# A change to a kernel

A Trainium2 kernel in raw Bass. Each change is traced through the code before it is run; then its result is given, and at the end why.

## The inputs

From the reference program:

~~~python
D_MODEL = 1024
BATCH = 1
SEQ = 256
DEPTH = 2
N_HEADS = 16
HEAD_DIM = D_MODEL // N_HEADS
D_FF = ((8 * D_MODEL // 3 + 127) // 128) * 128
CONV_WIDTH = 3
CHUNK = 64
Q_BLOCK = 128
N_A_LAYERS = DEPTH // 2
N_B_LAYERS = DEPTH - N_A_LAYERS
RMS_EPS = 1e-6
FORGET_BIAS = 3.0
N_MIXERS = 2
N_ATTN_LAYERS = (DEPTH + 1) // 2
N_REC_LAYERS = DEPTH // 2
HEAD_DIM_2 = 64
N_HEADS_2 = D_MODEL // HEAD_DIM_2
N_KV_HEADS = 2
GROUP = N_HEADS_2 // N_KV_HEADS
ATTN_WIDTH = N_HEADS_2 * HEAD_DIM_2
KV_WIDTH = N_KV_HEADS * HEAD_DIM_2
ATTN_IN = 2 * ATTN_WIDTH + 2 * KV_WIDTH
WINDOW = 128
ATTN_BLOCK = 128
ROPE_THETA = 500000.0
ROPE_DIM = HEAD_DIM_2 // 4
REC_HEADS = 8
REC_KEY_DIM = 128
REC_VALUE_DIM = D_MODEL // REC_HEADS
FORGET_DIM = REC_HEADS * REC_KEY_DIM
REC_WIDTH = REC_HEADS * REC_VALUE_DIM
REC_IN = 2 * FORGET_DIM + 2 * REC_WIDTH
REC_CHUNK = 32
NORM_EPS = 1e-6
_drawn_inputs = setup_inputs
def setup_inputs(seed=0):
    out = dict(first_inputs(seed))
    for name, value in second_inputs(seed + 1).items():
        if name != "x":
            out[name + "_2"] = value
    return out
def setup_inputs(seed=0):
    import zlib
    import numpy as np
    out = dict(_drawn_inputs(seed))
    spreads = {}
    factors = {'pre_norm_w_2': 3.141,
     'post_norm_w_2': 4.831,
     'attn_sinks_2': 5.254,
     'rec_lb_logits_2': 2.802,
     'rec_gnorm_w_2': 27.207,
     'attn_b_out_2': 8.0}
    for name, (base, spread) in spreads.items():
        noise = np.random.default_rng([zlib.crc32(name.encode()), seed]).standard_normal(out[name].shape)
        drawn = base * np.exp(spread * noise) if base else spread * noise
        out[name] = __import__('jax').numpy.asarray(drawn.astype(out[name].dtype))
    for name, factor in factors.items():
        out[name] = (out[name] * factor).astype(out[name].dtype)
    return out
~~~

## The kernel

This version passes the check below. Parts that the changes do not touch are left out, as marked.

~~~python
from contextlib import ExitStack
import numpy as np
import concourse.bass as bass
from concourse import mybir
F32 = mybir.dt.float32
F32R = mybir.dt.float32r
BF16 = mybir.dt.bfloat16
I32 = mybir.dt.int32
I8 = mybir.dt.int8
ALU = mybir.AluOpType
ACT = mybir.ActivationFunctionType
AX = mybir.AxisListType
P = 128
# ... lines 14 to 17 left out
H = 16
F2 = 48
DH = D // H
FF = 2816
NJ = FF // 256
# ... lines 23 to 31 left out
HL = 3
# ... lines 33 to 39 left out
U0, E0 = {}, {}
# ... lines 41 to 43 left out
    U0[_name], E0[_name] = _u, len(V_FREED)
# ... lines 45 to 60 left out
def build(nc, stream, pvec, post_g, x_in, wf, bf, b_in, b_out, sinks, gnorm, pos, out):
    with ExitStack() as ctx:
        def sb(name, shape, dt=F32):
            return ctx.enter_context(nc.sbuf_tensor(name, shape, dt))
        def sem(name):
            return ctx.enter_context(nc.semaphore(name))
# ... lines 67 to 81 left out
        ident = sb("ident", [P, P])
# ... lines 83 to 104 left out
        mx = sb("mx", [P, 2, H, 2])
        sums = sb("sums", [P, 2, H, 2])
        esink = sb("esink", [P, H, 2])
        rsum = sb("rsum", [P, 2, H, 2])
        lbv = sb("lbv", [P, 5, KT])
        rst = sb("rst", [P, 6, TT * REC_H])
        psC = ctx.enter_context(nc.psum_tensor("psC", [P, 4, 512], F32))
        psD = ctx.enter_context(nc.psum_tensor("psD", [P, 4, 512], F32))
        psD_rows = psD[:, :, :].rearrange("p (t b) n -> p t (b n)", t=TT)
        raw_loaded = [sem(f"raw_loaded{i}") for i in range(RAW)]
        hi_done = sem("hi_done")
        lo_done = sem("lo_done")
        unit_done = sem("unit_done")
        chunk_freed_v = sem("chunk_freed_v")
        chunk_freed_s = sem("chunk_freed_s")
        x_loaded = [sem(f"x_loaded{i}") for i in range(TT)]
        pv_loaded = sem("pv_loaded")
        small_loaded = sem("small_loaded")
        gbc_loaded = sem("gbc_loaded")
        bias_loaded = sem("bias_loaded")
        ident_made = sem("ident_made")
        consts_pool = sem("consts_pool")
        consts_act = sem("consts_act")
        consts_dve = sem("consts_dve")
        act_step = sem("act_step")
        dve_step = sem("dve_step")
        pool_step = sem("pool_step")
        norm_ss = sem("norm_ss")
        norm_half = sem("norm_half")
        norm_guess = sem("norm_guess")
        row_scale = sem("row_scale")
        diag_made = sem("diag_made")
        scale_spread = sem("scale_spread")
        scale_copied = sem("scale_copied")
        raw_kept = sem("raw_kept")
        rows_done = sem("rows_done")
        xT_turned = sem("xT_turned")
        xT_hi_done = sem("xT_hi_done")
# ... lines 143 to 149 stand in the diff
        rope = {n: sem(f"rope_{n}") for n in ("arg", "sin", "z", "silu", "applied", "q_turned", "q_copied", "k_turned", "k_copied")}
        ffn = [{n: sem(f"ffn{i}_{n}") for n in ("scaled", "centre", "tap1", "gate", "up", "gelu", "g", "g_hi", "g_lo")} for i in range(2)]
        rec = {n: sem(f"rec_{n}") for n in ("v1", "s1", "silu", "ready", "kdiff", "qdiff", "kexp", "qexp", "kx", "qx", "level", "cross", "crossed",
                                            "picked", "o", "osq", "oss", "oguess", "gated", "turned", "ohi", "olo")}
        stored = sem("stored")
        block = ctx.enter_context(nc.Block())
        def region(at, n):
            return arena[:, at:at + n]
        st_abs = [region(384 * i, 384) for i in range(2)]
# ... lines 159 to 166 stand in the diff
        wf_hi, wf_lo = (a[:, 4:6, :].rearrange("p k t -> p (k t)")[:, 0:KT * F2].rearrange("p (k n) -> p k n", k=KT)
                        for a in (oT_hi, oT_lo))
# ... lines 169 to 172 left out
        cv = region(0, 2048).rearrange("p (b g a t) -> p b g a t", b=2, g=2, a=2)
        ge = region(2048, 1024).rearrange("p (b n) -> p b n", b=2)
        gf = region(3072, 512)
        xs = region(3584, 1024).rearrange("p (g a t) -> p g a t", g=2, a=2)
        qk_tok = region(2304, 2304).rearrange("p (t w) -> p t w", t=TT)
        kdup = region(4608, 512).rearrange("p (t g r d) -> p t g r d", t=TT, g=2, r=2)
        rtmp = region(5120, 1152).rearrange("p (i n d) -> p i n d", i=4, d=ROPE_HALF)
        bin_bc = region(6272, 1280)
        bout_bc = region(7552, 1024)
        ysb = region(8576, 2048).rearrange("p (t n) -> p t n", t=TT)
        gated_t = region(10624, 512).rearrange("p (b n) -> p b n", b=2)
        cum = region(0, 2048)
        kk = region(2048, 2048)
        X = [region(4096, 2048), region(6144, 2048)]
        sc_diag = region(8192, 2048)
        sc_cross = region(10240, 1024)
# ... lines 189 to 195 left out
        def bank(e, b):
            return psC[:, 2 * (e % 2) + b, :]
        def unit_hi(u):
            return w_hi[:, u % HL, :]
        def unit_lo(u):
            return w_lo[:, u % HL, :]
        def rows_wait(i, tt, c):
            if i in (1, 3):
                done = 2 * tt + c + 1
                return (rows_done, ROWS0[i] + done) if done < 4 else (unit_done, U0_END[i])
            if c == 0:
                return unit_done, U0_END[i] - 2
# ... lines 208 to 237 left out
        def _(pool):
            nc.gpsimd.memset(ident[:, :], 0.0).then_inc(pool_step, 1)
# ... lines 240 to 262 left out
            def keep(view, op, fill, base, pattern, mult):
                return nc.gpsimd.affine_select(out=view, in_=view, compare_op=op, fill=fill, base=base,
                                               pattern=pattern, channel_multiplier=mult)
            keep(ident_b[:, :], ALU.not_equal, 1.0, 0, [[-1, P]], 1).then_inc(consts_pool, 1)
            keep(mask_level[:, 0, :], ALU.not_equal, 1.0, 0, [[-1, P]], 1).then_inc(consts_pool, 1)
            keep(neg_tri[:, :], ALU.is_ge, 0.0, 0, [[-1, P]], 1).then_inc(consts_pool, 1)
            for a in (0, 256):
                keep(mask_stick[:, a:a + P], ALU.is_gt, NEG, 0, [[1, P]], -1).then_inc(consts_pool, 1)
                keep(mask_causal[:, a:a + P], ALU.is_ge, NEG, 0, [[-1, P]], 1).then_inc(consts_pool, 1)
                keep(mask_window[:, a:a + P], ALU.is_ge, NEG, 0, [[-1, P]], 1).then_inc(consts_pool, 1)
            keep(mask_window[:, P:2 * P], ALU.is_gt, NEG, 0, [[1, P]], -1).then_inc(consts_pool, 1)
            for base in (0, -32):
                keep(sel, ALU.not_equal, 1.0, base, [[-1, H], [0, P]], 1).then_inc(pool_step, 1)
                done += 1
                pool.wait_ge(pool_step, done)
            for li, m in enumerate(LEVELS[:7]):
                half = level_view(mask_level[:, li + 1, :], m)[:, :, 1, :]
                keep(half, ALU.is_ge, 0.0, 0, [[-2 * m, P // (2 * m)], [0, m]], 1).then_inc(pool_step, 1)
                done += 1
            pool.wait_ge(pool_step, done)
# ... lines 283 to 288 stand in the diff
            for i in range(1, 5):
                next_gain(i)
# ... lines 291 to 294 left out
            for li, m in enumerate(LEVELS):
                c4, l4, x4, k4 = (level_view(a, m) for a in (cum, LV, X[li % 2], kk))
# ... lines 297 to 301 left out
                nc.gpsimd.tensor_tensor(l4[:, :, 0, :], ref, c4[:, :, 0, :], ALU.subtract).then_inc(rec["kdiff"], 1)
# ... lines 303 to 307 left out
        def _(act):
            steps = [0]
            def settle(ins):
                ins.then_inc(act_step, 1)
                steps[0] += 1
                act.wait_ge(act_step, steps[0])
            nsplit = [0]
            def split_hi(u, slot, raw_slot, loads, peeled):
                act.wait_ge(raw_loaded[raw_slot], 16 * loads)
                if not peeled or u >= HL:
                    act.wait_ge(unit_done, u - HL + 1)
                nc.scalar.activation(w_hi[:, slot, :], raw[:, raw_slot, :], ACT.Copy).then_inc(hi_done, 1)
            def split_to(n):
                for u in range(nsplit[0], min(n, NU)):
                    split_hi(u, u % HL, u % RAW, u // RAW + 1, True)
                nsplit[0] = max(nsplit[0], min(n, NU))
            def mean_square(n, tt, c, src, junk):
                nc.scalar.activation(junk, src, ACT.Square, scale=D ** -0.5,
                                     accum_out=st[:, n, c, tt:tt + 1]).then_inc(norm_ss, 1)
                if c:
# ... lines 328 to 330 left out
                    nc.scalar.activation(st[:, n, 6, tt:tt + 1], st[:, n, 5, tt:tt + 1], ACT.Exp, scale=-0.5).then_inc(norm_guess, 1)
            def junk(tt, c):
                return kT[:, 4 * tt:4 * tt + 4, :].rearrange("p k t -> p (k t)")[:, 512 * c:512 * c + 512]
            def pre(n, gain):
                for b in range(4):
# ... lines 336 to 341 left out
                    if n == 2 and b == 3:
                        for kept in range(4):
                            act.wait_ge(xT_lo_done, xt_base(n) + kept + 1)
                            nc.scalar.activation(hn_T[:, 2 * kept:2 * kept + 2, :].rearrange("p k t -> p (k t)"),
                                                 psC[:, xbank(n, kept), :], ACT.Copy).then_inc(raw_kept, 1)
# ... lines 347 to 350 left out
            def post(i):
                for tt in range(TT):
                    for c in range(2):
# ... lines 354 to 356 left out
                        else:
                            act.wait_ge(*rows_wait(i, tt, c))
                            src = psD[:, 2 * tt + c, :]
                        mean_square(2 * i + 1, tt, c, src, junk(tt, c))
            def chunk_wait(name, c):
                act.wait_ge(unit_done, U0[name] + 2 * c + 2)
            def evac(name, c, dst, n):
                chunk_wait(name, c)
                act.wait_ge(row_scale, TT * n + 2)
                nc.scalar.activation(dst, bank(E0[name] + c, 1), ACT.Copy, scale=st[:, 2 * n, 4, 1:2]).then_inc(chunk_freed_s, 1)
            def conv_ffn(layer):
                f, u0, e0 = ffn[layer], U0[f"ffn{layer}"], E0[f"ffn{layer}"]
                def centre(j, par):
                    for g in range(2):
                        act.wait_ge(f["scaled"], 2 * j + g + 1)
# ... lines 372 to 378 left out
                    nc.scalar.activation(ge[:, par, :], cv[:, par, 0, :, :].rearrange("p a t -> p (a t)"),
                                         ACT.Gelu_apprx_tanh).then_inc(f["gelu"], 1)
# ... lines 381 to 387 stand in the diff
                    centre(j, j % 2)
                    if j < NJ - 1:
                        split_to(u0 + 3 * j + 4)
                    gelu(j, j % 2)
                    if j < NJ - 1:
                        split_to(u0 + 3 * j + 5)
                    gate_hi(j, j % 2, True)
                for j in range(3):
                    chunk(j)
                with act.Fori(0, (NJ - 5) // 2) as i:
                    for par in range(2):
                        j = 2 * i + (3 + par)
                        def split(k):
                            first = u0 + 3 * (3 + par) + k
                            split_hi(first + 6 * i, first % HL, first % RAW, i * (6 // RAW) + (first // RAW + 1), False)
                        split(2)
                        centre(j, (3 + par) % 2)
                        split(3)
                        gelu(j, (3 + par) % 2)
                        split(4)
                        gate_hi(j, (3 + par) % 2, False)
                nsplit[0] = u0 + 3 * (NJ - 2) + 2
                for j in (NJ - 2, NJ - 1):
                    chunk(j)
# ... lines 412 to 417 stand in the diff
                            act.wait_ge(s["keep"], i - 1)
                        nc.scalar.activation(st_exp[i % 2], st_abs[i % 2], ACT.Exp, scale=-1.0).then_inc(s["exp"], 1)
                    if 0 <= i - 2 < H:
                        j = i - 2
                        act.wait_ge(s["later"], j + 1)
                        if j >= 3:
                            act.wait_ge(s["out"], j - 2)
                        nc.scalar.activation(st_prob[j % 3], psD[:, j % 4, 0:384], ACT.Exp).then_inc(s["prob"], 1)
                    if i < H:
                        act.wait_ge(s["exp"], i + 1)
                        nc.scalar.activation(st_exp[i % 2], st_exp[i % 2], ACT.Ln, bias=1.0).then_inc(s["ln"], 1)
                    if i >= 5 and (i - 4) % 2 and (i - 5) // 2 * 2 + 1 < H:
                        p = (i - 5) // 2
                        act.wait_ge(s["out"], 2 * p + 2)
# ... lines 432 to 456 stand in the diff
                        else:
                            act.wait_ge(s["out"], 2 * p + 2)
                            src = psC[:, p % 2, 0:T]
                        nc.scalar.activation(oT_hi[:, p, :], src, ACT.Copy).then_inc(s["ohi"], 1)
# ... lines 461 to 471 left out
            nc.scalar.activation(neg_tri_r[:, :], neg_tri[:, :], ACT.Copy).then_inc(consts_act, 1)
            nc.scalar.activation(neg_ones_r[:, :], neg_ones[:, :], ACT.Copy).then_inc(consts_act, 1)
            act.wait_ge(rope["arg"], 1)
            nc.scalar.activation(cosin[:, :, :, :], ang[:, 2:4, :, :], ACT.Sin).then_inc(rope["sin"], 1)
            exp_and_ln()
            split_to(U0["sb_v"] + 2)
# ... lines 478 to 484 stand in the diff
            pre(1, "ffn_pre0")
            split_to(U0["ffn0"] + 2)
            pre_stats(1)
            act.wait_ge(small_loaded, 16 * 7)
            nc.scalar.activation(wf_hi, wf_sb, ACT.Copy).then_inc(consts_act, 1)
# ... lines 490 to 498 left out
            for k in range(KT):
                act.wait_ge(raw_kept, k // 2 + 1)
                nc.scalar.activation(oT_hi[:, k, :], hn_T[:, k, :], ACT.Copy, scale=col("fox_pre", k)).then_inc(xT_hi_done, 1)
            split_to(U0["fox_v"] + 2)
            act.wait_ge(forget["bias"], 1)
            settle(nc.scalar.activation(ftmp[:, 1, :], ftmp[:, 1, :], ACT.Exp, scale=-1.0))
            nc.scalar.activation(ftmp[:, 1, :], ftmp[:, 1, :], ACT.Ln, bias=1.0).then_inc(forget["ln"], 1)
# ... lines 506 to 512 stand in the diff
            pre(3, "ffn_pre1")
            split_to(U0["ffn1"] + 2)
# ... lines 515 to 521 left out
            pre_stats(4)
            split_to(U0["at_o"] + 2)
            for k in range(KT):
# ... lines 525 to 531 stand in the diff
            pre(5, "rec_pre")
            split_to(U0["rec_f"] + 2)
            pre_stats(5)
            split_to(U0["rec_f"] + 3)
            act.wait_ge(rec["v1"], 1)
            settle(nc.scalar.activation(lbv[:, 1, :], lbv[:, 1, :], ACT.Exp, scale=-1.0))
            nc.scalar.activation(lbv[:, 1, :], lbv[:, 1, :], ACT.Ln, bias=1.0).then_inc(rec["s1"], 1)
            def log1p_exp(x, n):
                act.wait_ge(rec["v1"], n)
                settle(nc.scalar.activation(x, x, ACT.Exp, scale=-1.0))
                nc.scalar.activation(x, x, ACT.Ln, bias=1.0).then_inc(rec["s1"], 1)
            split_to(U0["rec_q"] + 2)
            log1p_exp(X[0], 2)
            split_to(U0["rec_q"] + 4)
            log1p_exp(X[1], 3)
            act.wait_ge(rec["v1"], 4)
            for k in range(KT):
                ins = nc.scalar.activation(kk[:, T * k:T * k + T], kk[:, T * k:T * k + T], ACT.Exp, bias=lbv[:, 3, k:k + 1])
# ... lines 550 to 554 left out
            def level_exps(li):
# ... lines 556 to 558 left out
                nc.scalar.activation(l4[:, :, 1, :], q4[:, :, 1, :], ACT.Exp).then_inc(rec["qexp"], 1)
                act.wait_ge(rec["kdiff"], li + 1)
                nc.scalar.activation(l4[:, :, 0, :], l4[:, :, 0, :], ACT.Exp).then_inc(rec["kexp"], 1)
# ... lines 562 to 577 left out
            for tt in range(TT):
# ... lines 579 to 581 left out
                nc.scalar.activation(X[0][:, tt * D:tt * D + D], psD_rows[:, tt, :], ACT.Square).then_inc(rec["osq"], 1)
# ... lines 583 to 585 left out
                nc.scalar.activation(rst[:, 2, r], rst[:, 1, r], ACT.Exp, scale=-0.5).then_inc(rec["oguess"], 1)
            for b in range(4):
                act.wait_ge(rec["turned"], 2 * b + 2 + KT)
                nc.scalar.activation(oT_hi[:, 2 * b:2 * b + 2, :].rearrange("p k t -> p (k t)"), psC[:, b, :], ACT.Copy).then_inc(rec["ohi"], 1)
# ... lines 590 to 592 left out
        def _(dve):
            steps = [0]
            def settle(ins):
                ins.then_inc(dve_step, 1)
                steps[0] += 1
                dve.wait_ge(dve_step, steps[0])
# ... lines 599 to 602 left out
            def split_lo(u, slot, raw_slot):
                dve.wait_ge(hi_done, u + 1)
                V.tensor_tensor(w_lo[:, slot, :], raw[:, raw_slot, :], w_hi[:, slot, :].bitcast(F32),
                                ALU.subtract).then_inc(lo_done, 1)
            def split_to(n):
                for u in range(nsplit[0], min(n, NU)):
                    split_lo(u, u % HL, u % RAW)
                nsplit[0] = max(nsplit[0], min(n, NU))
# ... lines 611 to 644 left out
            def post(i):
                n = 2 * i + 1
                dve.wait_ge(gbc_loaded, 16 * (i + 1))
                for tt in range(TT):
                    for c in range(2):
                        cols = slice(512 * c, 512 * c + 512)
                        if i == 4:
                            dve.wait_ge(*rows_wait(i, tt, c))
                            V.tensor_tensor(ysb[:, tt, cols], psD[:, 2 * tt + c, :], bout_bc[:, cols], ALU.add).then_inc(ysum, 1)
# ... lines 654 to 666 left out
            def chunk_wait(name, c):
                dve.wait_ge(unit_done, U0[name] + 2 * c + 2)
# ... lines 669 to 689 left out
            def conv_ffn(layer):
                f, u0, e0 = ffn[layer], U0[f"ffn{layer}"], E0[f"ffn{layer}"]
                def scaled(j, e, up_done):
                    dve.wait_ge(unit_done, up_done)
                    for g in range(2):
                        V.tensor_tensor(xs[:, g], along(psC[:, 2 * (e % 2) + g, :]), row_bc, ALU.mult).then_inc(f["scaled"], 1)
                def taps(j, par):
                    for g in range(2):
                        dve.wait_ge(f["centre"], 2 * j + g + 1)
                        for back, name in ((1, "tap1"), (2, "gate" if g == 0 else "up")):
# ... lines 700 to 707 left out
                def product(j, par):
                    dve.wait_ge(f["gelu"], j + 1)
                    dve.wait_ge(f["up"], j + 1)
                    V.tensor_tensor(gf, ge[:, par, :], cv[:, par, 1, :, :].rearrange("p a t -> p (a t)"),
                                    ALU.mult).then_inc(f["g"], 1)
                def gate_lo(j, par):
                    dve.wait_ge(f["g_hi"], j + 1)
                    V.tensor_tensor(gT_lo[:, par].rearrange("p a t -> p (a t)"), gf,
# ... lines 716 to 722 stand in the diff
                    product(j, j % 2)
                    if j < NJ - 1:
                        split_to(u0 + 3 * j + 5)
                    gate_lo(j, j % 2)
                for j in range(3):
                    chunk(j)
                with dve.Fori(0, (NJ - 5) // 2) as i:
                    for par in range(2):
                        j = 2 * i + (3 + par)
                        def split(k):
                            first = u0 + 3 * (3 + par) + k
                            split_lo(first + 6 * i, first % HL, first % RAW)
                        split(2)
                        scaled(j, e0 + 3 + par, u0 + 3 * j + 1)
                        taps(j, (3 + par) % 2)
                        split(3)
                        product(j, (3 + par) % 2)
                        split(4)
                        gate_lo(j, (3 + par) % 2)
                nsplit[0] = u0 + 3 * (NJ - 2) + 2
                for j in (NJ - 2, NJ - 1):
                    chunk(j)
# ... lines 745 to 750 stand in the diff
                            dve.wait_ge(s["exp"], i - 1)
                        magnitude(st_abs[i % 2], psD[:, i % 4, 0:384]).then_inc(s["abs"], 1)
                    if 0 <= i - 1 < H:
                        j = i - 1
# ... lines 755 to 765 stand in the diff
                        V.tensor_tensor(oT_lo[:, p, :], psC[:, p % 2, 0:T], oT_hi[:, p, :].bitcast(F32),
# ... lines 767 to 777 stand in the diff
                        else:
                            V.tensor_scalar(nmx[:, w, i, :], mx[:, w, i, :], -1.0, None, ALU.mult).then_inc(s["max"], 1)
                    if 0 <= i - 1 < H:
                        j = i - 1
                        dve.wait_ge(s["exp"], j + 1)
# ... lines 783 to 793 stand in the diff
                            V.tensor_tensor(gated_t[:, p % 2, :], src, zT[:, p, :], ALU.mult).then_inc(s["gated"], 1)
                            src = gated_t[:, p % 2, :]
                        dve.wait_ge(s["ohi"], p + 1)
                        V.tensor_tensor(oT_lo[:, p, :], src, oT_hi[:, p, :].bitcast(F32), ALU.subtract).then_inc(s["olo"], 1)
# ... lines 798 to 812 left out
            settle(V.tensor_scalar(ang[:, 1, :, :], ang[:, 1, :, :], MAGIC, None, ALU.subtract))
# ... lines 814 to 829 left out
                else:
                    evac_features("sb_qk", c, kT, first=2)
# ... lines 832 to 838 stand in the diff
            pre(1, "ffn_pre0")
            split_to(U0["ffn0"] + 2)
# ... lines 841 to 844 left out
            V.tensor_tensor(wf_lo, wf_sb, wf_hi.bitcast(F32), ALU.subtract).then_inc(consts_dve, 1)
# ... lines 846 to 856 left out
            for k in range(KT):
                dve.wait_ge(xT_hi_done, xt_base(2) + 4 + k + 1)
                V.scalar_tensor_tensor(oT_lo[:, k, :], hn_T[:, k, :], col("fox_pre", k), oT_hi[:, k, :].bitcast(F32),
                                       ALU.mult, ALU.subtract).then_inc(xT_lo_done, 1)
            dve.wait_ge(forget["product"], 1)
            settle(V.tensor_tensor(ftmp[:, 0, :], psD[0:F2, 1, 0:T], scale_row[0:F2, :], ALU.mult))
# ... lines 863 to 866 left out
            dve.wait_ge(forget["ln"], 1)
            settle(V.scalar_tensor_tensor(ftmp[:, 2, :], ftmp[:, 0, :], 0.0, ftmp[:, 1, :], ALU.min, ALU.subtract))
# ... lines 869 to 875 left out
            V.scalar_tensor_tensor(neg_f[32:F2], ftmp[32:F2, 1, :], -1.0, neg_f[32:F2].bitcast(F32), ALU.mult, ALU.subtract)
            V.tensor_copy(sel_r, sel).then_inc(forget["cum"], 1)
# ... lines 878 to 884 stand in the diff
            pre(3, "ffn_pre1")
            split_to(U0["ffn1"] + 2)
# ... lines 887 to 906 left out
            dve.wait_ge(unit_done, U0["at_kv"] + 1)
# ... lines 908 to 916 left out
            for tt in range(TT):
# ... lines 918 to 925 left out
                V.tensor_tensor(x1, t[0], t[1], ALU.subtract)
# ... lines 927 to 934 left out
            for b in range(4):
                ins = V.tensor_scalar(qT[:, 2 * b:2 * b + 2, :].rearrange("p k t -> p (k t)"), psD[:, b, :], QSCALE, None, ALU.mult)
            ins.then_inc(rope["q_copied"], 1)
            split_to(U0["at_z"] + 6)
# ... lines 939 to 945 stand in the diff
            pre(5, "rec_pre")
            split_to(U0["rec_f"] + 2)
# ... lines 948 to 950 left out
            settle(V.tensor_tensor(lbv[:, 0, :], col("lb1", 0, 8), col("lb0", 0, 8), ALU.subtract))
            magnitude(lbv[:, 1, :], lbv[:, 0, :]).then_inc(rec["v1"], 1)
            dve.wait_ge(rec["s1"], 1)
            settle(V.scalar_tensor_tensor(lbv[:, 2, :], lbv[:, 0, :], 0.0, lbv[:, 1, :], ALU.min, ALU.subtract))
            settle(V.tensor_tensor(lbv[:, 3, :], lbv[:, 2, :], lbv[:, 0, :], ALU.subtract))
# ... lines 956 to 962 left out
            magnitude(X[0], LV).then_inc(rec["v1"], 1)
            split_to(U0["rec_q"] + 3)
            dve.wait_ge(rec["s1"], 2)
            settle(V.scalar_tensor_tensor(kk, LV, 0.0, X[0], ALU.min, ALU.subtract))
# ... lines 967 to 969 left out
            magnitude(X[1], cum).then_inc(rec["v1"], 1)
            split_to(U0["rec_q"] + 4)
            for k in range(KT):
                ins = V.tensor_scalar(head(X[0], k), head(kk, k), lbv[:, 3, k:k + 1], lbv[:, 2, k:k + 1], ALU.add, ALU.max)
            settle(ins)
            V.tensor_tensor(kk, kk, LV, ALU.subtract).then_inc(rec["v1"], 1)
# ... lines 976 to 978 left out
            settle(V.tensor_tensor(X[0], X[0], X[1], ALU.add))
            split_to(U0["rec_q"] + 6)
            for g in range(TT * REC_H):
                ins = V.tensor_tensor_scan(cum[:, P * g:P * g + P], ones_row[:, 0:P], X[0][:, P * g:P * g + P], 0.0,
# ... lines 983 to 989 left out
            def query_diff(li):
# ... lines 991 to 997 left out
                else:
                    ref = c4[:, :, 0, m - 1:m].to_broadcast([P, T * REC_H // (2 * m), m])
                    V.tensor_tensor(l4[:, :, 1, :], c4[:, :, 1, :], ref, ALU.subtract).then_inc(rec["qdiff"], 1)
# ... lines 1001 to 1040 left out
            for tt in range(TT):
# ... lines 1042 to 1045 left out
                V.tensor_reduce(rst[:, 0, r], X[0][:, rows].rearrange("p (h v) -> p h v", v=P), AX.X, ALU.add).then_inc(rec["oss"], 1)
# ... lines 1047 to 1055 left out
            for b in range(4):
                dve.wait_ge(rec["ohi"], b + 1)
                dst = oT_lo[:, 2 * b:2 * b + 2, :].rearrange("p k t -> p (k t)")
                V.tensor_tensor(dst, psC[:, b, :], oT_hi[:, 2 * b:2 * b + 2, :].rearrange("p k t -> p (k t)").bitcast(F32),
                                ALU.subtract).then_inc(rec["olo"], 1)
# ... lines 1061 to 1063 left out
        def _(pe):
# ... lines 1065 to 1069 left out
            def turn(n):
                if n == 0:
                    pe.wait_ge(ident_made, 1)
                for tt in range(TT):
                    for k in range(KT):
# ... lines 1075 to 1079 left out
                        nc.tensor.transpose(psC[:, xbank(n, k // 2), at:at + P], h[:, tt, k * P:k * P + P], ident[:, :]).then_inc(xT_turned, 1)
            def spread_scales(n):
# ... lines 1082 to 1084 left out
                MM(psD[:, 0, 0:T], neg_ones[:, :], scale_diag[:, :], start=True, stop=True).then_inc(scale_spread, 1)
# ... lines 1086 to 1091 left out
            def features_half(u, uslot, e, half, xt):
                hi = w_hi[:, uslot, :].rearrange("p (k n) -> p k n", k=4)
                lo = w_lo[:, uslot, :].rearrange("p (k n) -> p k n", k=4)
# ... lines 1095 to 1102 left out
                ins.then_inc(unit_done, 1)
# ... lines 1104 to 1114 left out
            def tokens_half(u, outs, half, xt):
                hi = unit_hi(u).rearrange("p (k n) -> p k n", k=4)
                lo = unit_lo(u).rearrange("p (k n) -> p k n", k=4)
# ... lines 1118 to 1123 left out
                ins.then_inc(unit_done, 1)
# ... lines 1125 to 1134 left out
            def gather(name, xt):
                u = U0[name]
                for half in range(2):
                    tokens_half(u + half, [psD[:, 2 * tt, :] for tt in range(TT)], half, xt)
                parts = [[a(u + 2 + half).rearrange("p (k n) -> p k n", k=4) for a in (unit_hi, unit_lo)] for half in range(2)]
                for tt in range(TT):
                    for half in range(2):
                        if tt == 0:
                            pe.wait_ge(lo_done, u + 2 + half + 1)
                        hi, lo = parts[half]
                        for k in range(4):
                            kk_ = 4 * half + k
                            ins = product3(psD[:, 2 * tt + 1, :], (xt[0][:, kk_, tt * P:tt * P + P], xt[1][:, kk_, tt * P:tt * P + P]),
                                           (hi[:, k, :], lo[:, k, :]), start=(kk_ == 0), stop=(kk_ == KT - 1))
                        if tt:
                            ins.then_inc(unit_done, 1)
                        elif half:
                            ins.then_inc(rows_done, 1)
            def conv_ffn(layer):
                f, u0, e0 = ffn[layer], U0[f"ffn{layer}"], E0[f"ffn{layer}"]
                xt = (xT_hi, xT_lo)
                pre_n = 1 + 2 * layer
                def down(d, u, uslot, par, first, last):
                    hi = w_hi[:, uslot, :].rearrange("p (k n) -> p k n", k=2)
                    lo = w_lo[:, uslot, :].rearrange("p (k n) -> p k n", k=2)
                    pe.wait_ge(lo_done, u + 1)
                    pe.wait_ge(f["g_lo"], d + 1)
                    for tt in range(TT):
                        for c in range(2):
                            for k in range(2):
                                ins = product3(psD[:, 2 * tt + c, :],
                                               (gT_hi[:, par, k, tt * P:tt * P + P], gT_lo[:, par, k, tt * P:tt * P + P]),
                                               (hi[:, k, 512 * c:512 * c + 512], lo[:, k, 512 * c:512 * c + 512]),
                                               start=(first and k == 0), stop=(last and k == 1))
# ... lines 1169 to 1176 stand in the diff
                        wait_banks(e)
                    for half in range(2):
                        if j == 0:
                            x_wait(pre_n, half)
# ... lines 1181 to 1190 stand in the diff
                        first = u0 + 3 * j0 - 1
                        pe.wait_ge(f["scaled"], 4 * i + 2 * (j0 - 1))
# ... lines 1193 to 1202 stand in the diff
                pe.wait_ge(chunk_freed_v, V_FREED[E0["sb_v"] + 1])
                pe.wait_ge(chunk_freed_s, S_FREED[E0["sb_v"] + 1])
                for i in range(H + 3):
                    if i < H:
                        p0, k = DH * (i % 2), i // 2
                        if i >= 4:
                            pe.wait_ge(s["prob"], i - 3)
                        z = psD[:, i % 4, :]
                        MM(z[:, 0:384], ident_b[:, :], mask_stick[:, :], start=True, stop=False, skip_group_check=True)
                        MM(z[:, 0:T], kT[p0:p0 + DH, k, 0:P], qT[p0:p0 + DH, k, :], start=False, stop=False, skip_group_check=True)
                        MM(z[:, T:384], kT[p0:p0 + DH, k, P:T], qT[p0:p0 + DH, k, P:T], start=False, stop=False,
# ... lines 1214 to 1220 stand in the diff
                            ins = MM(z[:, P:T], neg_ones_r[:, :], part[:, T:384], start=False, stop=(part is not st_khi[j % 3]),
                                     skip_group_check=True)
                        ins.then_inc(s["later"], 1)
                    if 0 <= i - 3 < H:
                        j = i - 3
                        pe.wait_ge(s["prob"], j + 1)
                        if j % 2 == 0 and j >= 4:
                            pe.wait_ge(s["olo"], j // 2 - 1)
                        value(j, st_prob[j % 3], j * DH).then_inc(s["out"], 1)
            def value(j, probT, vcol):
                p0 = DH * (j % 2)
                o = psC[p0:p0 + DH, (j // 2) % 2, 0:T]
                MM(o, vt[:, 0, vcol:vcol + DH], probT[:, 0:T], start=True, stop=False, skip_group_check=True)
# ... lines 1234 to 1246 stand in the diff
                            MM(z[:, 0:P], sel_r[:, i, :], neg_f[:, 0:P], start=False, stop=False, skip_group_check=True)
                            MM(z[:, P:384], sel_r[:, i, :], neg_f, start=False, stop=False, skip_group_check=True)
# ... lines 1249 to 1264 stand in the diff
                        value(j, sm_pT[j % 3], (j // 8 if w else j) * DH).then_inc(s["out"], 1)
            xt = (xT_hi, xT_lo)
# ... lines 1267 to 1271 left out
            pe.wait_ge(sz["olo"], H // 2)
            gather("sb_o", ot)
# ... lines 1274 to 1277 left out
            for half in range(2):
                x_wait(2, half)
                for k in range(4 * half, 4 * half + 4):
                    ins = product3(psD[0:F2, 1, 0:T], (wf_hi[:, k, :], wf_lo[:, k, :]), (xT_hi[:, k, :], xT_lo[:, k, :]),
# ... lines 1282 to 1292 left out
            pe.wait_ge(sm[0]["olo"], H // 2)
            gather("fox_o", ot)
# ... lines 1295 to 1306 left out
            ins.then_inc(unit_done, 1)
# ... lines 1308 to 1324 left out
            pe.wait_ge(sm[1]["olo"], H // 2)
# ... lines 1326 to 1358 left out
            def outputs(tt):
                for g in range(REC_H):
                    o = psD[:, 2 * tt + g // 4, P * (g % 4):P * (g % 4) + P]
# ... lines 1362 to 1370 left out
            for g in range(REC_H):
                ins = MM(psD[:, 2 + g // 4, P * (g % 4):P * (g % 4) + P], X[1][:, T * g:T * g + P], X[1][:, T * g + P:T * g + T],
# ... lines 1373 to 1379 left out
            for tt in range(TT):
                pe.wait_ge(rec["gated"], tt + 1)
                for k in range(KT):
                    at = (k % 2) * T + tt * P
                    nc.tensor.transpose(psC[:, k // 2, at:at + P], X[1][:, tt * D + k * P:tt * D + k * P + P],
                                        ident[:, :]).then_inc(rec["turned"], 1)
            pe.wait_ge(rec["olo"], 4)
# ... lines 1387 to 1389 left out
U0_END = [U0["sb_o"] + 4, U0["ffn0"] + 3 * NJ, U0["fox_o"] + 4, U0["ffn1"] + 3 * NJ, U0["at_o"] + 4, U0["rec_o"] + 4]
# ... lines 1391 to 1396 left out
def ffn_units(up, down):
    cols = np.stack([up[:, :FF].reshape(D, NJ, 256), up[:, FF:].reshape(D, NJ, 256)], axis=2)
# ... lines 1399 to 1407 stand in the diff
def kernel(**a):
    import concourse.bacc as bacc
# ... lines 1410 to 1441 left out
~~~

## The check

Each version is built for the chip and then run in the instruction-level simulator with its race detector on. The run must end, and the outputs must be finite and agree with the reference within bounds. A version can fail by a data race, a semaphore race, a deadlock, NaN or inf, wrong values, a read of memory that it has not written, or a refusal by the build. The simulator fills memory that was never written with NaN and refuses most reads of bytes that still belong to an earlier tile.

## Change 1, to the kernel above

~~~diff
--- before.py
+++ after.py
@@ -143,7 +143,7 @@
         xT_lo_done = sem("xT_lo_done")
         h_new = sem("h_new")
         ysum = sem("ysum")
-        sz = {n: sem(f"stick_{n}") for n in ("logit", "abs", "exp", "ln", "keep", "split", "later", "prob", "out", "ohi", "olo")}
+        sz = {n: sem(f"stick_{n}") for n in ("logit", "abs", "exp", "ln", "keep", "khi", "klo", "later", "prob", "out", "ohi", "olo")}
         sm = [{n: sem(f"{s}_{n}") for n in ("logit", "max", "exp", "norm", "turned", "pT", "out", "gated", "ohi", "olo")}
               for s in ("fox", "win")]
         forget = {n: sem(f"forget_{n}") for n in ("product", "bias", "exp", "ln", "cum")}
@@ -159,8 +159,8 @@
         st_exp = [region(768 + 384 * i, 384) for i in range(2)]
         st_keep = [region(1536 + 384 * i, 384) for i in range(3)]
         st_prob = [region(2688 + 384 * i, 384) for i in range(3)]
-        sm_p = [region(384 * i, 384) for i in range(3)]
-        sm_pT = [region(1152 + 384 * i, 384) for i in range(3)]
+        sm_p = [region(384 * i, 384) for i in range(4)]
+        sm_pT = [region(1536 + 384 * i, 384) for i in range(3)]
         flat = [a[:, :, :].rearrange("p k t -> p (k t)") for a in (xT_hi, xT_lo)]
         st_khi, st_klo = ([a[:, 384 * i:384 * i + 384] for i in range(3)] for a in flat)
         wf_sb = region(4608, KT * F2).rearrange("p (k n) -> p k n", k=KT)
@@ -283,6 +283,11 @@
             for li, m in enumerate(LEVELS[:7]):
                 half = level_view(mask_level[:, li + 1, :], m)[:, :, 1, :]
                 keep(half, ALU.is_ge, 0.0, m - 1, [[2 * m, P // (2 * m)], [0, m]], -1).then_inc(consts_pool, 1)
+            for j in range(H):
+                pool.wait_ge(sz["khi"], j + 1)
+                if j >= 3:
+                    pool.wait_ge(sz["later"], j - 2)
+                nc.gpsimd.tensor_tensor(st_klo[j % 3], st_keep[j % 3], st_khi[j % 3].bitcast(F32), ALU.subtract).then_inc(sz["klo"], 1)
             def next_gain(i):
                 pool.wait_ge(h_new, 2 * TT * i)
                 pool.dma_start(gbc[:, :], post_g[i].partition_broadcast(P)).then_inc(gbc_loaded, 16)
@@ -381,7 +386,7 @@
                 def gate_hi(j, par, peeled):
                     act.wait_ge(f["g"], j + 1)
                     if not peeled or j >= 2:
-                        act.wait_ge(unit_done, u0 + 3 * j - 1)
+                        act.wait_ge(unit_done, u0 + 3 * j - 1 + (2 if peeled and j == NJ - 1 else 0))
                     nc.scalar.activation(gT_hi[:, par].rearrange("p a t -> p (a t)"), gf, ACT.Copy).then_inc(f["g_hi"], 1)
                 def chunk(j):
                     split_to(u0 + 3 * j + 3)
@@ -412,6 +417,8 @@
             def stick():
                 s = sz
                 for i in range(H + 5):
+                    if i == 4:
+                        split_to(U0["sb_o"] + 3)
                     if i < H:
                         act.wait_ge(s["abs"], i + 1)
                         if i >= 2:
@@ -432,25 +439,27 @@
                         nc.scalar.activation(oT_hi[:, p, :], psC[:, p % 2, 0:T], ACT.Copy).then_inc(s["ohi"], 1)
             def softmax_attn(w):
                 s = sm[w]
-                for i in range(H + 5):
+                for i in range(H + 6):
+                    if i == 5:
+                        split_to(U0[("fox_o", "at_o")[w]] + 3)
                     if i < H:
                         act.wait_ge(s["max"], i + 1)
-                        if i >= 3:
-                            act.wait_ge(s["turned"], i - 2)
+                        if i >= 4:
+                            act.wait_ge(s["turned"], i - 3)
                         for q, (a, b) in enumerate(((0, P), (P, 384))):
-                            ins = nc.scalar.activation(sm_p[i % 3][:, a:b], psD[:, i % 2, a:b], ACT.Exp,
+                            ins = nc.scalar.activation(sm_p[i % 4][:, a:b], psD[:, i % 4, a:b], ACT.Exp,
                                                        bias=nmx[:, w, i, q:q + 1], accum_out=sums[:, w, i, q:q + 1])
                         if w:
                             ins = nc.scalar.activation(esink[:, i, :], nmx[:, w, i, :], ACT.Exp, bias=sink_bc[:, i:i + 1])
                         ins.then_inc(s["exp"], 1)
-                    if 0 <= i - 2 < H:
-                        j = i - 2
+                    if 0 <= i - 3 < H:
+                        j = i - 3
                         act.wait_ge(s["turned"], j + 1)
                         if j >= 3:
                             act.wait_ge(s["out"], j - 2)
-                        nc.scalar.activation(sm_pT[j % 3], psD[:, 2 + j % 2, 0:384], ACT.Copy).then_inc(s["pT"], 1)
-                    if i >= 5 and (i - 4) % 2 and (i - 5) // 2 * 2 + 1 < H:
-                        p = (i - 5) // 2
+                        nc.scalar.activation(sm_pT[j % 3], psC[:, 2 + j % 2, 0:384], ACT.Copy).then_inc(s["pT"], 1)
+                    if i >= 6 and i % 2 == 0 and (i - 6) // 2 * 2 + 1 < H:
+                        p = (i - 6) // 2
                         if w:
                             act.wait_ge(s["gated"], p + 1)
                             src = gated_t[:, p % 2, :]
@@ -478,7 +487,6 @@
             for c in range(2):
                 split_to(U0["sb_v"] + 2 * c + 4)
                 evac("sb_v", c, vt[:, 1, 512 * c:512 * c + 512], 0)
-            split_to(U0["sb_o"] + 3)
             stick()
             split_to(U0["ffn0"] + 1)
             post(0)
@@ -506,7 +514,6 @@
             for c in range(2):
                 split_to(U0["fox_v"] + 2 * c + 4)
                 evac("fox_v", c, vt[:, 1, 512 * c:512 * c + 512], 2)
-            split_to(U0["fox_o"] + 3)
             softmax_attn(0)
             split_to(U0["ffn1"] + 1)
             post(2)
@@ -525,7 +532,6 @@
                 act.wait_ge(rope["z"], k // 2 + 1)
                 nc.scalar.activation(zT[:, k, :], zT[:, k, :], ACT.Silu, bias=col("bz", k)).then_inc(rope["silu"], 1)
             exp_and_ln()
-            split_to(U0["at_o"] + 3)
             softmax_attn(1)
             split_to(U0["rec_f"] + 1)
             post(4)
@@ -716,7 +722,7 @@
                                     gT_hi[:, par].rearrange("p a t -> p (a t)").bitcast(F32), ALU.subtract).then_inc(f["g_lo"], 1)
                 def chunk(j):
                     split_to(u0 + 3 * j + 3)
-                    scaled(j, e0 + j, u0 + 3 * j + (1 if j else 2))
+                    scaled(j, e0 + j, u0 + 3 * j + (2 if j == 0 else 0 if j == NJ - 1 else 1))
                     taps(j, j % 2)
                     if j < NJ - 1:
                         split_to(u0 + 3 * j + 4)
@@ -745,6 +751,8 @@
             def stick():
                 s = sz
                 for i in range(H + 5):
+                    if i == 4:
+                        split_to(U0["sb_o"] + 3)
                     if i < H:
                         dve.wait_ge(s["logit"], i + 1)
                         if i >= 2:
@@ -755,11 +763,10 @@
                         dve.wait_ge(s["ln"], j + 1)
                         if j >= 3:
                             dve.wait_ge(s["later"], j - 2)
-                        kp, hi, lo = (b[j % 3] for b in (st_keep, st_khi, st_klo))
+                        kp, hi = st_keep[j % 3], st_khi[j % 3]
                         V.scalar_tensor_tensor(kp, psD[:, j % 4, 0:384], 0.0, st_exp[j % 2], ALU.max, ALU.add).then_inc(s["keep"], 1)
                         dve.wait_ge(s["keep"], j + 1)
-                        settle(V.tensor_copy(hi, kp))
-                        V.tensor_tensor(lo, kp, hi.bitcast(F32), ALU.subtract).then_inc(s["split"], 1)
+                        V.tensor_copy(hi, kp).then_inc(s["khi"], 1)
                     if i >= 5 and (i - 4) % 2 and (i - 5) // 2 * 2 + 1 < H:
                         p = (i - 5) // 2
                         dve.wait_ge(s["ohi"], p + 1)
@@ -767,11 +774,13 @@
                                         ALU.subtract).then_inc(s["olo"], 1)
             def softmax_attn(w):
                 s = sm[w]
-                for i in range(H + 5):
+                for i in range(H + 6):
+                    if i == 5:
+                        split_to(U0[("fox_o", "at_o")[w]] + 3)
                     if i < H:
                         dve.wait_ge(s["logit"], i + 1)
-                        V.tensor_reduce(mx[:, w, i, 0:1], psD[:, i % 2, 0:P], AX.X, ALU.max)
-                        settle(V.tensor_reduce(mx[:, w, i, 1:2], psD[:, i % 2, P:384], AX.X, ALU.max))
+                        V.tensor_reduce(mx[:, w, i, 0:1], psD[:, i % 4, 0:P], AX.X, ALU.max)
+                        settle(V.tensor_reduce(mx[:, w, i, 1:2], psD[:, i % 4, P:384], AX.X, ALU.max))
                         if w:
                             V.tensor_scalar(nmx[:, w, i, :], mx[:, w, i, :], sink_bc[:, i:i + 1], -1.0, ALU.max,
                                             ALU.mult).then_inc(s["max"], 1)
@@ -783,11 +792,11 @@
                         if w:
                             settle(V.tensor_tensor(sums[:, w, j, :], sums[:, w, j, :], esink[:, j, :], ALU.add))
                         settle(V.reciprocal(rsum[:, w, j, :], sums[:, w, j, :]))
-                        V.tensor_scalar(sm_p[j % 3][:, 0:P], sm_p[j % 3][:, 0:P], rsum[:, w, j, 0:1], None, ALU.mult)
-                        V.tensor_scalar(sm_p[j % 3][:, P:384], sm_p[j % 3][:, P:384], rsum[:, w, j, 1:2], None,
+                        V.tensor_scalar(sm_p[j % 4][:, 0:P], sm_p[j % 4][:, 0:P], rsum[:, w, j, 0:1], None, ALU.mult)
+                        V.tensor_scalar(sm_p[j % 4][:, P:384], sm_p[j % 4][:, P:384], rsum[:, w, j, 1:2], None,
                                         ALU.mult).then_inc(s["norm"], 1)
-                    if i >= 5 and (i - 4) % 2 and (i - 5) // 2 * 2 + 1 < H:
-                        p = (i - 5) // 2
+                    if i >= 6 and i % 2 == 0 and (i - 6) // 2 * 2 + 1 < H:
+                        p = (i - 6) // 2
                         src = psC[:, p % 2, 0:T]
                         if w:
                             dve.wait_ge(s["out"], 2 * p + 2)
@@ -832,7 +841,6 @@
             for c in range(2):
                 split_to(U0["sb_v"] + 2 * c + 4)
                 evac("sb_v", c, vt[:, 0, 512 * c:512 * c + 512], 0)
-            split_to(U0["sb_o"] + 3)
             stick()
             split_to(U0["ffn0"] + 1)
             post(0)
@@ -878,7 +886,6 @@
             for c in range(2):
                 split_to(U0["fox_q"] + 2 * c + 4)
                 evac_features("fox_q", c, qT, QSCALE)
-            split_to(U0["fox_o"] + 3)
             softmax_attn(0)
             split_to(U0["ffn1"] + 1)
             post(2)
@@ -939,7 +946,6 @@
             evac_features("at_z", 1, zT, None, rope["z"])
             dve.wait_ge(rope["k_turned"], 1)
             V.tensor_copy(kT[:, 0:2, :].rearrange("p k t -> p (k t)"), psC[:, 0, :]).then_inc(rope["k_copied"], 1)
-            split_to(U0["at_o"] + 3)
             softmax_attn(1)
             split_to(U0["rec_f"] + 1)
             post(4)
@@ -1169,8 +1175,8 @@
                             if last and (tt, c) != (1, 1):
                                 ins.then_inc(rows_done, 1)
                     ins.then_inc(unit_done, 1)
-                def chunk(j):
-                    e, u = e0 + j, u0 + 3 * j - (1 if j else 0)
+                def up(j, u):
+                    e = e0 + j
                     if j >= 2:
                         pe.wait_ge(f["scaled"], 2 * (j - 1))
                     else:
@@ -1181,10 +1187,12 @@
                         features_half(u + half, (u + half) % HL, e, half, xt)
                     if j == 0:
                         spread_scales(pre_n)
-                    else:
-                        down(j - 1, u + 2, (u + 2) % HL, (j - 1) % 2, j == 1, False)
-                for j in range(3):
-                    chunk(j)
+                def down_peeled(j, u):
+                    down(j, u, u % HL, j % 2, j == 0, j == NJ - 1)
+                up(0, u0)
+                for j in range(1, 3):
+                    up(j, u0 + 3 * j - 1)
+                    down_peeled(j - 1, u0 + 3 * j + 1)
                 with pe.Fori(0, (NJ - 5) // 2) as i:
                     for par in range(2):
                         j0 = 3 + par
@@ -1193,10 +1201,11 @@
                         for half in range(2):
                             features_half(first + half + 6 * i, (first + half) % HL, e0 + j0, half, xt)
                         down(2 * i + (j0 - 1), first + 2 + 6 * i, (first + 2) % HL, (j0 - 1) % 2, False, False)
-                for j in (NJ - 2, NJ - 1):
-                    chunk(j)
-                u = u0 + 3 * NJ - 1
-                down(NJ - 1, u, u % HL, (NJ - 1) % 2, False, True)
+                u = u0 + 3 * NJ - 7
+                up(NJ - 2, u)
+                up(NJ - 1, u + 2)
+                for i in range(3):
+                    down_peeled(NJ - 3 + i, u + 4 + i)
             def stick():
                 s = sz
                 pe.wait_ge(consts_act, 2)
@@ -1214,7 +1223,7 @@
                            skip_group_check=True).then_inc(s["logit"], 1)
                     if 0 <= i - 2 < H:
                         j = i - 2
-                        pe.wait_ge(s["split"], j + 1)
+                        pe.wait_ge(s["klo"], j + 1)
                         z = psD[:, j % 4, :]
                         for part in (st_khi[j % 3], st_klo[j % 3]):
                             MM(z[:, 0:384], neg_tri_r[:, :], part, start=False, stop=False, skip_group_check=True)
@@ -1234,13 +1243,13 @@
                 return MM(o[:, P:T], vt[:, 1, vcol:vcol + DH], probT[:, T:384], start=False, stop=True, skip_group_check=True)
             def softmax_attn(w):
                 s = sm[w]
-                for i in range(H + 4):
+                for i in range(H + 5):
                     if i < H:
                         p0, k = DH * (i % 2), i // 2
                         kk_ = i // 8 if w else k
-                        if i >= 2:
-                            pe.wait_ge(s["exp"], i - 1)
-                        z = psD[:, i % 2, :]
+                        if i >= 4:
+                            pe.wait_ge(s["exp"], i - 3)
+                        z = psD[:, i % 4, :]
                         MM(z[:, 0:384], ident_b[:, :], (mask_window if w else mask_causal)[:, :], start=True, stop=False,
                            skip_group_check=True)
                         if not w:
@@ -1249,16 +1258,16 @@
                         MM(z[:, 0:P], qT[p0:p0 + DH, k, 0:P], kT[p0:p0 + DH, kk_, 0:P], start=False, stop=False, skip_group_check=True)
                         MM(z[:, P:384], qT[p0:p0 + DH, k, P:T], kT[p0:p0 + DH, kk_, :], start=False, stop=True,
                            skip_group_check=True).then_inc(s["logit"], 1)
-                    if 0 <= i - 2 < H:
-                        j = i - 2
+                    if 0 <= i - 3 < H:
+                        j = i - 3
                         pe.wait_ge(s["norm"], j + 1)
                         if j >= 2:
                             pe.wait_ge(s["pT"], j - 1)
                         for b in range(3):
-                            ins = nc.tensor.transpose(psD[:, 2 + j % 2, P * b:P * b + P], sm_p[j % 3][:, P * b:P * b + P], ident[:, :])
+                            ins = nc.tensor.transpose(psC[:, 2 + j % 2, P * b:P * b + P], sm_p[j % 4][:, P * b:P * b + P], ident[:, :])
                         ins.then_inc(s["turned"], 1)
-                    if 0 <= i - 3 < H:
-                        j = i - 3
+                    if 0 <= i - 4 < H:
+                        j = i - 4
                         pe.wait_ge(s["pT"], j + 1)
                         if j % 2 == 0 and j >= 4:
                             pe.wait_ge(s["olo"], j // 2 - 1)
@@ -1399,9 +1408,9 @@
     ups = column_units(cols.reshape(D, NJ * 512)).reshape(NJ, 2, P, UNIT)
     downs = down.reshape(NJ, 2, P, D).transpose(0, 2, 1, 3).reshape(NJ, P, UNIT)
     order = [ups[0, 0], ups[0, 1]]
-    for j in range(1, NJ):
+    for j in range(1, NJ - 2):
         order += [ups[j, 0], ups[j, 1], downs[j - 1]]
-    order.append(downs[NJ - 1])
+    order += [*ups[NJ - 2], *ups[NJ - 1], *downs[NJ - 3:]]
     return np.stack(order)
 def per_partition(v):
     return v.reshape(-1, P).T
~~~

### Trace

1. Inventory in diff order.
 - `sz`: "split" replaced by "khi" and "klo" (one more semaphore).
 - `sm_p` gets 4 regions, [0,1536); `sm_pT` moves to [1536,2688) of the arena.
 - Pool: new loop of 16 subtractions writing `st_klo`.
 - ACT `gate_hi`: wait raised by 2 for j = NJ-1.
 - ACT and DVE `stick`/`softmax_attn`: the `split_to(..._o + 3)` calls move inside, at i == 4 and i == 5.
 - `softmax_attn`: logits over psD banks 0..3, transposes in psC banks 2..3, `sm_p` mod 4, transposes/pT/values one trip later, output pair at even i from 6.
 - DVE `scaled`: the wait for j = NJ-1 changes. DVE `stick` loses the low subtraction.
 - PE: `chunk` becomes `up` and `down_peeled`; the tail runs up 9, up 10, down 8, 9, 10. The host's `order` follows.

2. FFN unit numbers, NJ = 11, relative to u0. Host: ups[0] at 0,1; for j = 1..8 ups at 3j-1, 3j and downs[j-1] at 3j+1, so down 7 is 25. Then ups[9] 26,27; ups[10] 28,29; downs 8,9,10 at 30,31,32, which makes 33. PE: `up(0, u0)`; j = 1,2 use 3j-1 and `down_peeled(j - 1, u0 + 3 * j + 1)`; the Fori covers 3..8, with last down 7 at 25. The tail `u = u0 + 3 * NJ - 7` is 26, then 28, then u+4+i = 30,31,32 for d = 8,9,10. Streams agree; `last` is true only for d = 10, unit 32, so `U0_END` = u0+33 still holds.

3. FFN waits. `scaled`: j=9 gives 27+1 = 28 (units 26,27 done), j=10 gives 30+0 (28,29 done). Is `gT` overwritten early? `gate_hi(9)` waits 26, so unit 25 = down 7 is done. `gate_hi(10)` waits 30-1+2 = 31, so unit 30 = down 8 is done. Both match the parity buffer's last reader. Up 10 reuses up 8's psC pair: `pe.wait_ge(f["scaled"], 2 * (j - 1))` = 18, which is both groups of j = 8.

4. Can the tail deadlock through the three weight slots? After the Fori, `nsplit` is 29. ACT chunk(9): unit 29 needs unit 26 done (up 9, which needs only units 26, 27 and scaled(7)). Unit 30 needs 27. Unit 31 needs 28, the first half of up 10, which needs low unit 28 and scaled(8); both are past. chunk(10): unit 32 needs 29, available after low unit 29, split at the top of DVE chunk(9). Down 8 then needs g_lo 9, down 9 g_lo 10, down 10 g_lo 11, each produced without a later down except gate_hi(10) on down 8. No cycle. ACT's read of `gf` is still protected: product(10) follows gate_lo(9), which waited `g_hi`.

5. Stick, Pool side. DVE j: `keep`, self-wait, then `V.tensor_copy(hi, kp).then_inc(s["khi"], 1)`. Pool waits khi ≥ j+1 and writes `st_klo[j%3]`; PE waits klo ≥ j+1, which covers khi as well. Reuse at j=3: DVE waits later ≥ 1, and later(0) follows klo(0), so Pool has finished reading keep[0] and khi[0], and PE has read both parts. Pool's own wait `later ≥ j-2` is also 1 at j=3, and 13 at j=15. Before trip 0, did PE finish reading `xT_lo` for sb_v? khi(0) descends from logit(0), which PE issues behind those matmuls, and the Trainium skill on TensorE states that matmuls start and complete in program order.

6. Pool legality and position. All operands are SBUF (arena, xT buffers), so the Pool ban on PSUM is not touched. Operands are the same elementwise partitions, and klo fires on completion of the instruction. The loop sits behind the constant masks and ahead of `next_gain(1)`, which waits h_new 4, produced only after the stick output; nothing printed behind it is needed by stick. The tile is written by the same subtraction as before on another engine; no printed line limits that dtype to DVE.

7. Moved splits. Does DVE at i == 4 in stick block ACT from reaching its i == 4? ACT finishing i=3 needs abs(3), keep up to 2 and later(1); DVE has issued abs(3) in trip 3, and klo(1) from trip 2 feeds PE. ACT therefore arrives. In softmax, ACT finishing i=4 needs max(4) from DVE trip 4 and turned(1), from norm(1) in DVE trip 2. It arrives too. The unit_done waits concern units u-3, projection units that PE processes before attention, or earlier. The first reader, the `_o` gather, waits lo_done.

8. Softmax counts. PE logit i waits exp ≥ i-3 from i=4: exp(i-4) is done, same bank i%4; the DVE maximum of that bank precedes it by `max`. ACT at i=4 waits turned ≥ 1, covering sm_p[0]. Transpose j at trip j+3 waits norm j+1 and pT ≥ j-1 (copy j-2, same psC bank). pT(j) on ACT trip j+3; at j=3 it waits out ≥ 1, freeing sm_pT[0]. value(j) at PE trip j+4. Tail: value(15) at trip 19 of 21; pairs p=0 at i=6, p=7 at i=20 within range(22). Eight pairs, so olo reaches 8 as the gather wants.

9. Softmax cycle check, middle trip. value(8) at PE trip 12 waits olo ≥ 3, pair 2, DVE trip 10. DVE trip 10 needs logit(10), exp(9), out ≥ 6 for w=1 (value 5, PE trip 9) and ohi 3 from ACT trip 10. ACT trip 10 needs max(10), made earlier in DVE trip 10, turned(7) from PE trip 10, and out ≥ 5. PE trip 10 needs exp(6) and norm(7), DVE trip 8. All point backwards.

10. PSUM ownership. Values use psC banks 0..1 (`(j // 2) % 2`), transposes 2..3. Are banks 2..3 still being evacuated from projections? transpose(0) waits norm(0), which follows DVE's last evac and, through exp(0), ACT's last `evac`; the skill describes both queues as strict FIFO. psD logits 2 and 3 now start without an exp wait. For w=1 those banks were read by the `QSCALE` copies into `qT`; the logits read `qT`, and `q_copied` fires on the fourth copy. For w=0 banks 2..3 were last read by `post(1)`, upstream of h. PE's waits before the softmax calls are left out. The later gather into psD follows olo 8, behind every exp.

11. Arena. sm_pT[2] is [2304,2688), the head of `qk_tok`. ACT writes it after turned ≥ 3, and PE's transposes of `qk_tok` precede the logits in order, after DVE's rotation. For w=0 the range was `ge` of ffn0, long finished; `ge` of ffn1 is written after the gather. Views in lines 169 to 172 are not visible.

12. No fault is met. The riskiest new access is Pool's `st_klo` write feeding PE, closed by `pe.wait_ge(s["klo"], j + 1)` and `pool.wait_ge(sz["later"], j - 2)`; next is psC banks 2..3, closed by the norm and pT waits. Residual doubt lies in the unprinted arena views and the waits before softmax. The forecast is that the version passes.

Verdict before the run: it passes the check (chance of passing: 87 in 100).

### Result

The version deadlocked.

~~~text
DeadlockException: Deadlock detected!
simulate(): machine quiescent with 65 timeline(s) still parked — deadlock:
  core 0 I-241: parked on SemWait { wait: SyncWait { sync_type: semaphore, id: 133, ant_name: Some("h_new"), wait_mode: sem_ge_imm, wait_value: Some(12), wait_reg: None }, receive_overhead_ns: 8 }
  core 0 I-2731: parked on SemWait { wait: SyncWait { sync_type: semaphore, id: 103, ant_name: Some("hi_done"), wait_mode: sem_ge_imm, wait_value: Some(60), wait_reg: None }, receive_overhead_ns: 7 }
  core 0 I-6306: parked on SemWait { wait: SyncWait { sync_type: semaphore, id: 104, ant_name: Some("lo_done"), wait_mode: sem_ge_imm, wait_value: Some(60), wait_reg: None }, receive_overhead_ns: 29 }
[cut]
~~~

## Trying a fix

The printed waiters are one for `h_new` 12 (Pool's `next_gain(3)`, since 2 * TT * 3 = 12), one for `hi_done` 60 and one for `lo_done` 60; the other timelines are cut. The last two fit DVE's and PE's waits for unit 59. From `U0_END`, ffn0 likely ends at 49, so with four units per projection in the order k, v, q, `fox_v` starts at 53, `fox_q` at 57 and `fox_o` at 61. ACT's last split before attention is `split_to(U0["fox_v"] + 2 * c + 4)`, to 59. Deleting `split_to(U0["fox_o"] + 3)` sends it to wait for `max` 1, while DVE, still in the `fox_q` loop, needs unit 59's high part first. DVE's last projection split reaches 63, so ACT must reach `fox_o` + 2 before `softmax_attn(0)`. The printed limits of stick (`sb_v` + 6) and window attention (`at_z` + 6, `at_o` + 2) likely match across engines.

~~~diff
--- before.py
+++ after.py
@@ -515,4 +515,5 @@
                 split_to(U0["fox_v"] + 2 * c + 4)
                 evac("fox_v", c, vt[:, 1, 512 * c:512 * c + 512], 2)
+            split_to(U0["fox_o"] + 2)
             softmax_attn(0)
             split_to(U0["ffn1"] + 1)
~~~

ACT now supplies every high part that DVE's projection splits ask for, before it waits for a maximum. The restored call is one unit shorter than the passing kernel's, so its `unit_done` waits are a subset; the third output unit stays at trip 5. The run likely finished stick and the ffn0 tail. The four-bank softmax, the transposes in `psC`, the moved `sm_pT` over unprinted arena views and the ffn1 tail are still unproven, and carry most of the remaining risk. Chance of passing: 84 in 100.

The patched version passed the check.

The pass confirms that splitting up to `fox_o` + 2 before `softmax_attn(0)` removes the deadlock, though the patched version was not run on a chip. It cures the fault and keeps the third output unit at `if i == 5`. ACT only gives up deferring the two output units that DVE's second `fox_q` split likely asks for anyway. The unit numbers and the order of the projections were guesses at left-out lines, marked as likely.

## Why change 1 failed

The rule comes from the code: an engine cannot pass its own wait, so ACT's splits behind `act.wait_ge(s["max"], i + 1)` cannot serve what DVE needs before it makes that maximum. Before the change, `split_to(U0["fox_o"] + 3)` stood ahead of the call and also caught up the last query units. The same semaphore cycle would hang a chip (not run).

The trace in hindsight. Step 7 went wrong. It took the moved `split_to` as one that readies only output units: "The first reader, the `_o` gather, waits lo_done." Yet `split_to` runs `range(nsplit[0], min(n, NU))`, so it also catches up every unit still unsplit. The step tested whether ACT reaches i == 4 or 5 given the loop's own semaphores, but not whether DVE could enter the fox loop at all, so its "It arrives too" is false for the fox call.

Comparing what stands before each loop on the two engines would have shown it. In stick, both end on `sb_v` + 6. In the window attention, ACT has `split_to(U0["at_o"] + 2)`. In fox, ACT ends on `fox_v` while DVE ends on `fox_q`, whose units likely come later (the table of unit numbers is left out). Step 12's "No fault is met" and its forecast are therefore false, although it left a general doubt on "the waits before softmax". Steps 2 to 4, on the FFN units and slots, recount correctly.

To carry over. When a catch-up call such as `split_to(n)` is moved into a loop, compute the counter reached just before it on each engine, and check that every unit needed before the loop's first wait can be met is already covered.
